# A change to a kernel

A Trainium2 kernel in Tile for eight cores. Each change is traced through the code before it is run; then its result is given, and at the end why.

## The reference

~~~python
import jax, jax.numpy as jnp
from jax import lax
import numpy as np
D_MODEL = 1024
BATCH = 1
SEQ = 2048
DEPTH = 1
HEAD_DIM = 64
N_Q_HEADS = 8
N_KV_HEADS = 2
GROUP = N_Q_HEADS // N_KV_HEADS
ATTN_WIDTH = N_Q_HEADS * HEAD_DIM
KV_WIDTH = N_KV_HEADS * HEAD_DIM
WINDOW = 128
BLOCK = 128
ROT_DIM = HEAD_DIM // 4
ROPE_THETA = 500000.0
CONV_WIDTH = D_MODEL - ATTN_WIDTH
CONV_K = 3
MIX_WIDTH = ATTN_WIDTH + CONV_WIDTH
IN_SPLITS = [ATTN_WIDTH, KV_WIDTH, KV_WIDTH, ATTN_WIDTH,
             CONV_WIDTH, CONV_WIDTH, CONV_WIDTH, CONV_WIDTH]
IN_WIDTH = sum(IN_SPLITS)
EPS = 1e-5
kernel_name = "hybrid_swa_sink_shortconv_block"
def rms_norm(x, g):
    xf = x.astype(jnp.float32)
    y = xf * lax.rsqrt(jnp.mean(xf * xf, axis=-1, keepdims=True) + EPS)
    return (y * g.astype(jnp.float32)).astype(x.dtype)
def partial_rope(t, pos):
    half = ROT_DIM // 2
    inv_freq = ROPE_THETA ** (-jnp.arange(0, ROT_DIM, 2, dtype=jnp.float32) / ROT_DIM)
    ang = pos.astype(jnp.float32)[:, None] * inv_freq[None, :]
    cos = jnp.cos(ang)[None, :, None, :]
    sin = jnp.sin(ang)[None, :, None, :]
    rot = t[..., :ROT_DIM].astype(jnp.float32)
    x1, x2 = rot[..., :half], rot[..., half:]
    r = jnp.concatenate([x1 * cos - x2 * sin, x2 * cos + x1 * sin], axis=-1)
    return jnp.concatenate([r.astype(t.dtype), t[..., ROT_DIM:]], axis=-1)
def sliding_window_sink_attention(q, k, v, sinks):
    B, S, _, D = q.shape
    nb = S // BLOCK
    qb = q.reshape(B, nb, BLOCK, N_KV_HEADS, GROUP, D)
    kb = k.reshape(B, nb, BLOCK, N_KV_HEADS, D)
    vb = v.reshape(B, nb, BLOCK, N_KV_HEADS, D)
    pad = ((0, 0), (1, 0), (0, 0), (0, 0), (0, 0))
    kk = jnp.concatenate([jnp.pad(kb, pad)[:, :-1], kb], axis=2)
    vv = jnp.concatenate([jnp.pad(vb, pad)[:, :-1], vb], axis=2)
    scale = 1.0 / np.sqrt(D)
    s = jnp.einsum('bnqkgd,bnskd->bnkgqs', qb, kk,
                   preferred_element_type=jnp.float32) * scale
    qi = jnp.arange(BLOCK)[:, None]
    kj = jnp.arange(2 * BLOCK)[None, :]
    delta = qi + BLOCK - kj
    band = (delta >= 0) & (delta < WINDOW)
    valid = (jnp.arange(nb)[:, None] * BLOCK + kj - BLOCK) >= 0
    mask = (band[None] & valid[:, None, :])[None, :, None, None]
    s = jnp.where(mask, s, -jnp.inf)
    sink = sinks.astype(jnp.float32).reshape(N_KV_HEADS, GROUP)[None, None, :, :, None, None]
    m = jnp.maximum(jnp.max(s, axis=-1, keepdims=True), sink)
    p = jnp.exp(s - m)
    denom = jnp.sum(p, axis=-1, keepdims=True) + jnp.exp(sink - m)
    prob = (p / denom).astype(v.dtype)
    o = jnp.einsum('bnkgqs,bnskd->bnqkgd', prob, vv,
                   preferred_element_type=jnp.float32)
    return o.reshape(B, S, N_Q_HEADS * D).astype(q.dtype)
def causal_short_conv(u, w):
    S = u.shape[1]
    up = jnp.pad(u, ((0, 0), (CONV_K - 1, 0), (0, 0)))
    y = w[0] * up[:, 0:S]
    for j in range(1, CONV_K):
        y = y + w[j] * up[:, j:j + S]
    return y
def setup_float32(seed: int = 0) -> dict:
    key = jax.random.key(0)
    ks = jax.random.split(key, 8)
    f32 = jnp.float32
    x = jax.random.normal(ks[0], (BATCH, SEQ, D_MODEL), f32)
    norm_g = 1.0 + 0.02 * jax.random.normal(ks[1], (D_MODEL,), f32)
    w_in = jax.random.normal(ks[2], (D_MODEL, IN_WIDTH), f32) * D_MODEL ** -0.5
    sinks = 0.5 * jax.random.normal(ks[3], (N_Q_HEADS,), f32)
    conv_w = jax.random.normal(ks[4], (CONV_K, CONV_WIDTH), f32) * CONV_K ** -0.5
    w_out = jax.random.normal(ks[5], (MIX_WIDTH, D_MODEL), f32) * MIX_WIDTH ** -0.5
    final_g = 1.0 + 0.02 * jax.random.normal(ks[6], (D_MODEL,), f32)
    return {"x": x, "norm_g": norm_g, "w_in": w_in, "sinks": sinks,
            "conv_w": conv_w, "w_out": w_out, "final_g": final_g}
def reference_float32(x, norm_g, w_in, sinks, conv_w, w_out, final_g):
    B, S, _ = x.shape
    pos = jnp.arange(S, dtype=jnp.int32)
    h = x
    for _ in range(DEPTH):
        xn = rms_norm(h, norm_g)
        proj = jnp.einsum('bsd,de->bse', xn, w_in)
        offs = list(np.cumsum(IN_SPLITS)[:-1])
        q, k, v, g_attn, b_gate, c_gate, h_in, g_conv = jnp.split(proj, offs, axis=-1)
        q = partial_rope(q.reshape(B, S, N_Q_HEADS, HEAD_DIM), pos)
        k = partial_rope(k.reshape(B, S, N_KV_HEADS, HEAD_DIM), pos)
        v = v.reshape(B, S, N_KV_HEADS, HEAD_DIM)
        attn = sliding_window_sink_attention(q, k, v, sinks)
        y_attn = attn * jax.nn.silu(g_attn)
        y_conv = b_gate * causal_short_conv(c_gate * h_in, conv_w)
        y_conv = y_conv * jax.nn.silu(g_conv)
        mix = jnp.concatenate([y_attn, y_conv], axis=-1)
        h = h + jnp.einsum('bse,ed->bsd', mix, w_out)
    return rms_norm(h, final_g)
_drawn_inputs = setup_float32
def setup_float32(seed=0):
    import zlib
    import numpy as np
    out = dict(_drawn_inputs(seed))
    spreads = {}
    factors = {'norm_g': 3.397, 'sinks': 64.0, 'final_g': 7.503}
    for name, (base, spread) in spreads.items():
        noise = np.random.default_rng([zlib.crc32(name.encode()), seed]).standard_normal(out[name].shape)
        drawn = base * np.exp(spread * noise) if base else spread * noise
        out[name] = __import__('jax').numpy.asarray(drawn.astype(out[name].dtype))
    for name, factor in factors.items():
        out[name] = (out[name] * factor).astype(out[name].dtype)
    return out
def setup_inputs():
    return {k: jnp.asarray(v).astype(jnp.bfloat16) for k, v in setup_float32(0).items()}
def reference(**inputs):
    out = reference_float32(**{k: v.astype(jnp.float32) for k, v in inputs.items()})
    return jax.tree.map(lambda v: v.astype(jnp.bfloat16), out)
~~~

## The kernel

This version passes the check below.

~~~python
import numpy as np
import ml_dtypes
from contextlib import ExitStack
from concourse import bass, mybir
from concourse.libnrt import PhysicalAddress, logical_to_physical_core_id
from concourse.replica_groups import get_dma_mask_from_physical
BF = mybir.dt.bfloat16
F32 = mybir.dt.float32
ALU = mybir.AluOpType
ACT = mybir.ActivationFunctionType
ET = mybir.EngineType
SEQ, D, NCORE = 2048, 1024, 8
TOK = SEQ // NCORE
KC = D // 128
QC, KCOL, VC, GA, BG, CG, HI, GC = 0, 512, 640, 768, 1280, 1792, 2304, 2816
EPS = 1e-5
NEG = -1e30
def input_shard_spec():
    return {"x": (None, ("core_a", "core_b", "hbm"), None)}
def _tables():
    freq = 500000.0 ** (-np.arange(0, 16, 2, dtype=np.float32) / 16.0)
    rope = np.zeros((NCORE, 128, 2, TOK), np.float32)
    flag = np.ones((NCORE, 128, 1), np.float32)
    flag[0] = 0.0
    for c in range(NCORE):
        pos = (c * TOK + np.arange(TOK)).astype(np.float32)
        ang = pos[None, :] * freq[:, None].astype(np.float32)
        rope[c, :, 0, :] = 1.0
        for h in range(2):
            rope[c, h * 64 : h * 64 + 8, 0] = np.cos(ang)
            rope[c, h * 64 + 8 : h * 64 + 16, 0] = np.cos(ang)
            rope[c, h * 64 : h * 64 + 8, 1] = -np.sin(ang)
            rope[c, h * 64 + 8 : h * 64 + 16, 1] = np.sin(ang)
    quads = (np.arange(128)[:, None] % 32 == np.arange(128)[None, :] % 32).astype(np.float32)
    return rope, flag, quads
def _phys(rank_base, rank):
    return logical_to_physical_core_id(rank_base + rank)
def _route(arm, dst_rank, engines=16):
    base = arm.logical - arm.logical % 8
    dst = _phys(base, dst_rank)
    mask = get_dma_mask_from_physical(int(arm) % 128, dst)
    bits = [b for b in range(16) if mask >> b & 1][:engines]
    pa = PhysicalAddress.from_phys(dst, node_id=arm.node_id_4)
    return dict(pid=pa.pnc, routing_id=pa.rid, dma_engine_mask=sum(1 << b for b in bits))
def _sent_by(arm, src_rank):
    base = arm.logical - arm.logical % 8
    full = bin(get_dma_mask_from_physical(_phys(base, src_rank), int(arm) % 128)).count("1")
    return min(full, 8) if src_rank in FAR else full
NEAR, FAR = (0, 1, 2, 3), (4, 5, 6, 7)
def kernel(tc, ins, outs):
    nc = tc.nc
    x, w_in, w_out = ins["x"], ins["w_in"], ins["w_out"]
    norm_g, sinks, conv_w, final_g = ins["norm_g"], ins["sinks"], ins["conv_w"], ins["final_g"]
    xr = x.rearrange("o s d -> (o s) d")
    outr = outs[0].rearrange("o s d -> (o s) d")
    bf = ml_dtypes.bfloat16
    rope_np, flag_np, quad_np = _tables()
    rope_d = nc.inline_tensor(rope_np.astype(bf), name="ropetab")
    flag_d = nc.inline_tensor(flag_np, name="flagtab")
    quad_d = nc.inline_tensor(quad_np, name="quadtab")
    with ExitStack() as st:
        cst = st.enter_context(tc.tile_pool(name="cst", bufs=1))
        wk = st.enter_context(tc.tile_pool(name="wk", bufs=2))
        ps = st.enter_context(tc.tile_pool(name="ps", bufs=8, space=bass.MemoryType.PSUM))
        def bank(dt=F32):
            return ps.tile([128, 512 if dt == F32 else 1024], dt, name="bank", tag="bank")
        recv = [cst.tile([128, NCORE, D], BF, name=f"recv{t}") for t in range(2)]
        HB = cst.tile([128, 3, 128], BF, name="HB")
        UH = cst.tile([128, 4, 2], BF, name="UH")
        cc = st.enter_context(
            tc.collective(
                replica_groups=[list(range(8))],
                shared_outs=[recv[1][:], recv[0][:], HB[:], UH[:]],
                sems=14,
            )
        )
        S_KV, S_U = cc.sems[0], cc.sems[1]
        S_NEAR, S_FAR = cc.sems[2:8], cc.sems[8:14]
        ident = cst.tile([128, 128], BF, name="ident")
        nc.gpsimd.memset(ident[:], 1.0)
        nc.gpsimd.affine_select(
            out=ident[:], in_=ident[:], compare_op=ALU.is_equal, fill=0.0, base=0, pattern=[[-1, 128]],
            channel_multiplier=1,
        )
        pid = nc.gpsimd.partition_id()
        xs = [cst.tile([128, D], BF, name=f"x{t}") for t in range(2)]
        small = cst.tile([8, 128], BF, name="small")
        smallw = cst.tile([128, 128], BF, name="smallw")
        nc.vector.memset(smallw[:], 0.0)
        nc.scalar.dma_start(out=small[:], in_=norm_g.rearrange("(k p) -> k p", p=128))
        nc.sync.dma_start(out=xs[1][:], in_=xr[128:256, :])
        nc.sync.dma_start(out=xs[0][:], in_=xr[0:128, :])
        win = cst.tile([128, KC, 3328], BF, name="win")
        wv = w_in.rearrange("(k p) c -> p k c", p=128)
        flight = []
        def paced(i, depth):
            if len(flight) >= depth:
                tc.add_manual_dep(
                    i.ins, flight[-depth].ins.name,
                    mybir.DependencyInfo(mybir.DependencyClass.Sync, mybir.DependencyReason.DATA),
                    reason="pace",
                )
            flight.append(i)
        def after(i, j):
            tc.add_manual_dep(
                i.ins, j.ins.name,
                mybir.DependencyInfo(mybir.DependencyClass.NoSync, mybir.DependencyReason.DATA),
                reason="order",
            )
            return i
        def load_w(c0, n, depth=3):
            paced(nc.sync.dma_start(out=win[:, :, c0 : c0 + n], in_=wv[:, :, c0 : c0 + n]), depth)
        nc.sync.dma_start(out=win[:, 0:4, KCOL : KCOL + 256], in_=wv[:, 0:4, KCOL : KCOL + 256])
        paced(nc.sync.dma_start(out=win[:, 4:8, KCOL : KCOL + 256], in_=wv[:, 4:8, KCOL : KCOL + 256]), 3)
        rope = cst.tile([128, 2, TOK], BF, name="rope")
        nc.gpsimd.dma_start(out=rope[:], in_=rope_d[bass.ds(pid, 1)].rearrange("c p a f -> (c p) a f"))
        flag = cst.tile([128, 1], F32, name="flag")
        nc.gpsimd.dma_start(out=flag[:], in_=flag_d[bass.ds(pid, 1), :, :].rearrange("c p f -> (c p) f"))
        nc.sync.dma_start(out=win[:, 0:4, QC : QC + 256], in_=wv[:, 0:4, QC : QC + 256])
        paced(nc.sync.dma_start(out=win[:, 4:8, QC : QC + 256], in_=wv[:, 4:8, QC : QC + 256]), 3)
        load_w(QC + 256, 256)
        nc.sync.dma_start(out=smallw[0:12, :], in_=conv_w.rearrange("j (t p) -> (j t) p", p=128))
        load_w(GA, 256)
        snk = cst.tile([128, 8], BF, name="snk")
        nc.sync.dma_start(out=snk[:], in_=sinks.rearrange("(o h) -> o h", o=1).partition_broadcast(128))
        load_w(GA + 256, 256)
        for half in range(2):
            for base in (CG, HI):
                load_w(base + 256 * half, 256)
        for half in range(2):
            for base in (GC, BG):
                load_w(base + 256 * half, 256)
        gfin2 = cst.tile([128, 512], BF, name="gfin2")
        gfin4 = cst.tile([128, 256], BF, name="gfin4")
        quadm = cst.tile([128, 128], F32, name="quadm")
        wout = cst.tile([128, KC, D], BF, name="wout")
        nc.sync.dma_start(out=quadm[:], in_=quad_d[:, :])
        for hf in (2, 3, 0, 1):
            paced(nc.sync.dma_start(
                out=wout[:, 2 * hf : 2 * hf + 2, :],
                in_=w_out[256 * hf : 256 * hf + 256, :].rearrange("(t p) c -> p t c", p=128),
            ), 4)
        xres = [cst.tile([128, 512], BF, name=f"xres{i}") for i in range(2)]
        for i in range(2):
            for c in range(2):
                nc.sync.dma_start(
                    out=xres[i][c * 64 : c * 64 + 64, :],
                    in_=xr[128 + 64 * i : 192 + 64 * i, c * 512 : c * 512 + 512],
                )
        gf = final_g.rearrange("(o h) -> o h", o=1)
        for n, g in ((2, gfin2), (4, gfin4)):
            w, p = D // n, 128 // n
            for c in range(n):
                nc.sync.dma_start(out=g[c * p : c * p + p, :], in_=gf[:, c * w : c * w + w].partition_broadcast(p))
        warm = cst.tile([128, 512], BF, name="warm")
        nc.vector.memset(warm[:], 0.0)
        mhalf = cst.tile([128, 1], F32, name="mhalf")
        nc.gpsimd.memset(mhalf[:], -0.5)
        epsc = cst.tile([128, 1], F32, name="epsc")
        nc.gpsimd.memset(epsc[:], EPS)
        ones = cst.tile([128, 128], BF, name="ones")
        nc.vector.memset(ones[:], 1.0)
        tiny = cst.tile([128, 1], F32, name="tiny")
        mixT = cst.tile([128, KC, TOK], BF, name="mixT")
        xgT = cst.tile([128, 2, KC, 128], BF, name="xgT")
        xnT = cst.tile([128, KC, TOK], BF, name="xnT")
        KV = cst.tile([128, 2, 3, 128], BF, name="KV")
        qT = cst.tile([128, 4, TOK], BF, name="qT")
        sg = cst.tile([128, 4, TOK], BF, name="sg")
        U = cst.tile([128, 4, 2 + TOK], BF, name="U")
        Y = cst.tile([128, 4, TOK], BF, name="Y")
        us = cst.tile([128, 4, 2], BF, name="us")
        pcol = cst.tile([128, 8], F32, name="pcol")
        wtap = cst.tile([128, 2, 12], BF, name="wtap")
        nsnk = cst.tile([128, 8], F32, name="nsnk")
        psnk = cst.tile([128, 8], F32, name="psnk")
        msq = cst.tile([128, 2], F32, name="msq")
        rin = cst.tile([128, 2], F32, name="rin")
        nrin = cst.tile([128, 2], F32, name="nrin")
        hrin = cst.tile([128, 2], F32, name="hrin")
        rb = cst.tile([128, TOK], F32, name="rb")
        st.enter_context(tc.manual_schedule(engines={ET.PE, ET.DVE, ET.Activation}))
        def dummy(n):
            for _ in range(n):
                wb = bank()
                nc.tensor.matmul(wb[:], lhsT=warm[:, 0:128], rhs=warm[:], start=True, stop=True)
        nc.scalar.activation(tiny[:], ones[:, 0:1], ACT.Exp)
        dummy(5)
        tp0 = bank(BF)
        nc.tensor.transpose(tp0[:, 0:8], small[:], ident[0:8, 0:8])
        nc.vector.tensor_copy(pcol[:, 0:8], tp0[:, 0:8])
        SPLIT = {1: 4, 0: 5}
        tps = {}
        for t in (1, 0):
            for a, b in ((0, SPLIT[t]), (SPLIT[t], KC)):
                tp = tps[t, a] = bank(BF)
                for k in range(a, b):
                    nc.tensor.transpose(
                        tp[:, (k - a) * 128 : (k - a + 1) * 128], xs[t][:, k * 128 : (k + 1) * 128], ident[:]
                    )
        for t in (1, 0):
            junk = wk.tile([128, D], BF, name="junk", tag="junk", bufs=2)
            nc.scalar.activation(junk[:], xs[t][:], ACT.Square, scale=1.0 / 32, accum_out=msq[:, t : t + 1])
            nc.gpsimd.tensor_tensor(msq[:, t : t + 1], msq[:, t : t + 1], epsc[:], ALU.add)
            nc.gpsimd.tensor_tensor(rin[:, t : t + 1], msq[:, t : t + 1], mhalf[:], ALU.pow)
        for t, a, b in ((1, 0, 4), (1, 4, 8), (0, 0, 5)):
            nc.vector.tensor_tensor(
                xgT[:, t, a:b],
                tps[t, a][:, 0 : (b - a) * 128].rearrange("p (k c) -> p k c", k=b - a),
                pcol[:].unsqueeze(2)[:, a:b].to_broadcast([128, b - a, 128]),
                ALU.mult,
            )
        for k in range(5, KC):
            nc.scalar.activation(
                xgT[:, 0, k], tps[0, 5][:, (k - 5) * 128 : (k - 4) * 128], ACT.Copy, scale=pcol[:, k : k + 1]
            )
        def proj(o, c0, t0, t1):
            for k in range(KC):
                nc.tensor.matmul(
                    o, lhsT=win[:, k, c0 : c0 + 128], rhs=xnT[:, k, t0:t1], start=(k == 0), stop=(k == KC - 1)
                )
        def proj_raw(o, c0, t, k0, k1):
            for k in range(k0, k1):
                nc.tensor.matmul(
                    o, lhsT=win[:, k, c0 : c0 + 128], rhs=xgT[:, t, k], start=(k == 0), stop=(k == KC - 1)
                )
        shuf = [(i ^ 8) if i < 16 else i for i in range(32)]
        def rotate(raw, nj, t0, t1):
            n = nj * (t1 - t0)
            sh = wk.tile([128, 512], BF, name="sh", tag="sh", bufs=2)
            nc.vector.stream_shuffle(sh[:, 0:n], raw[:, 0:n], shuf)
            v = lambda a: a[:, 0:n].rearrange("p (j t) -> p j t", j=nj)
            tb = lambda i: rope[:, i : i + 1, t0:t1].to_broadcast([128, nj, t1 - t0])
            nc.vector.tensor_tensor(v(sh), v(sh), tb(1), ALU.mult)
            nc.vector.tensor_tensor(v(raw), v(raw), tb(0), ALU.mult)
            return sh
        def raw_tile():
            return wk.tile([128, 512], BF, name="raw", tag="raw", bufs=2)
        nc.gpsimd.tensor_scalar(hrin[:], rin[:], 0.5, None, ALU.mult)
        kp, vp, rp = bank(), bank(), bank()
        dg = cst.tile([128, 2, 2, 128], BF, name="dg")
        for t in (1, 0):
            nc.vector.tensor_scalar(dg[:, 0, t], ident[:], rin[:, t : t + 1], None, ALU.mult)
            nc.vector.scalar_tensor_tensor(
                dg[:, 1, t], ident[:], rin[:, t : t + 1], dg[:, 0, t], ALU.mult, ALU.subtract
            )
        for t in (1, 0):
            for k0, k1 in ((0, 4), (4, KC)) if t else ((0, KC),):
                o = slice(t * 128, (t + 1) * 128)
                for k in range(k0, k1):
                    nc.tensor.matmul(
                        kp[:, o], lhsT=win[:, k, KCOL : KCOL + 128], rhs=xgT[:, t, k], start=(k == 0), stop=(k == KC - 1)
                    )
                for k in range(k0, k1):
                    nc.tensor.matmul(
                        vp[:, o], lhsT=xgT[:, t, k], rhs=win[:, k, VC : VC + 128], start=(k == 0), stop=(k == KC - 1)
                    )
        def scale_sum(t):
            o = rp[:, t * 128 : t * 128 + 128]
            for i in range(2):
                nc.tensor.matmul(o, lhsT=ones[:], rhs=dg[:, i, t], start=(i == 0), stop=(i == 1))
            if t == 0:
                nc.scalar.copy(rb[:], rp[:, 0:TOK])
                for u in (1, 0):
                    nc.scalar.activation(
                        KV[:, u, 2, :], vp[:, u * 128 : (u + 1) * 128], ACT.Copy, scale=hrin[:, u : u + 1]
                    )
        def scale_x(eng, a, b):
            return eng.tensor_tensor(
                xnT[:, a:b, :].rearrange("p k (t c) -> p k t c", t=2),
                xgT[:, :, a:b].rearrange("p t k c -> p k t c"),
                rb[:].rearrange("p (t c) -> p t c", t=2).unsqueeze(1).to_broadcast([128, b - a, 2, 128]),
                ALU.mult,
            )
        qp = {1: bank(), 0: bank()}
        scale_sum(1)
        for j in range(4):
            for k0, k1 in ((0, 4), (4, KC)) if j == 0 else ((0, KC),):
                for t in (1, 0):
                    proj_raw(qp[t][:, j * 128 : (j + 1) * 128], QC + j * 128, t, k0, k1)
                if k1 == 4:
                    scale_sum(0)
        qraw = {}
        for t in (1, 0):
            qraw[t] = raw_tile()
            nc.scalar.activation(qraw[t][:], qp[t][:], ACT.Copy, scale=0.125)
        def query_rope(t):
            sh = rotate(qraw[t], 4, t * 128, t * 128 + 128)
            v = lambda a: a[:].rearrange("p (j t) -> p j t", j=4)
            nc.vector.tensor_tensor(qT[:, :, t * 128 : t * 128 + 128], v(qraw[t]), v(sh), ALU.add)
        raw = wk.tile([128, TOK], BF, name="kraw")
        nc.vector.tensor_tensor(raw[:], kp[:, 0:TOK], rb[:], ALU.mult)
        xn = scale_x(nc.gpsimd, 4, 8)
        scale_x(nc.vector, 0, 4)
        sh = rotate(raw, 1, 0, TOK)
        for z in range(2):
            p = slice(z * 64, z * 64 + 64)
            nc.vector.tensor_tensor(
                KV[p, :, z, :],
                raw[p, 0:TOK].rearrange("p (t c) -> p t c", t=2),
                sh[p, 0:TOK].rearrange("p (t c) -> p t c", t=2),
                ALU.add,
            )
        for z in range(2):
            p, o = slice(z * 64, z * 64 + 64), slice(64 - z * 64, 128 - z * 64)
            nc.vector.tensor_copy(KV[o, :, z, :], KV[p, :, z, :])
        for arm in tc.SwitchCoreId([ET.Pool]):
            cc.remote_dma(HB[:], KV[:, 1], remote_sem=S_KV, **_route(arm, (arm.logical + 1) % 8, 8))
        cc.wait_inc(S_KV, 8, acquire=[HB[:]])
        nc.gpsimd.tensor_scalar(nrin[:], rin[:], -1.0, None, ALU.mult)
        msame = cst.tile([128, 128], BF, name="msame")
        msameT = cst.tile([128, 128], BF, name="msameT")
        for m, sign in ((msame, 1), (msameT, -1)):
            nc.gpsimd.memset(m[:], 1.0)
            nc.gpsimd.affine_select(
                out=m[:], in_=m[:], compare_op=ALU.is_ge, fill=0.0, base=0, pattern=[[-sign, 128]],
                channel_multiplier=sign,
            )
        VP = cst.tile([128, 128], BF, name="VP")
        VD = cst.tile([128, 2, 128], BF, name="VD")
        after(nc.gpsimd.tensor_tensor(VD[:, 1], KV[:, 1, 2], KV[:, 0, 2], ALU.subtract), xn)
        nc.gpsimd.tensor_scalar(VP[:], HB[:, 2], flag[:], None, ALU.mult)
        nc.gpsimd.tensor_tensor(VD[:, 0], KV[:, 0, 2], VP[:], ALU.subtract)
        fneg = cst.tile([128, 1], F32, name="fneg")
        after(nc.gpsimd.tensor_scalar(fneg[:], flag[:], -NEG, NEG, ALU.mult, ALU.add), xn)
        query_rope(1)
        tpw = bank(BF)
        nc.tensor.transpose(tpw[:, 0:128], smallw[:], ident[:])
        nc.vector.tensor_scalar(wtap[:, 1], tpw[:, 0:12], 0.5, None, ALU.mult)
        nc.vector.tensor_copy(wtap[:, 0], tpw[:, 0:12])
        nc.vector.tensor_scalar(nsnk[:], snk[:], -1.0, None, ALU.mult)
        nc.vector.tensor_copy(psnk[:], snk[:])
        query_rope(0)
        gp = {1: bank(), 0: bank()}
        def gate_mm(j):
            for t in (1, 0):
                for jj in (j, j + 1):
                    proj(gp[t][:, jj * 128 : (jj + 1) * 128], GA + jj * 128, t * 128, t * 128 + 128)
        gth = {}
        def gate_tanh(t):
            gth[t] = wk.tile([128, 512], BF, name="th", tag="th", bufs=2)
            nc.scalar.activation(gth[t][:], gp[t][:], ACT.Tanh, scale=0.5)
        def gate_attn(t):
            v = lambda a: a[:].rearrange("p (j t) -> p j t", j=4)
            nc.vector.scalar_tensor_tensor(
                sg[:, :, t * 128 : t * 128 + 128], v(gth[t]), 1.0, v(gp[t]), ALU.add, ALU.mult
            )
        class Att:
            pass
        att = []
        for t in range(2):
            a = Att()
            a.sb = {}
            a.PT = {}
            a.rmax = cst.tile([128, 8], F32, name=f"rmax{t}")
            a.nm = cst.tile([128, 8], F32, name=f"nm{t}")
            a.es = cst.tile([128, 8], F32, name=f"es{t}")
            a.den = cst.tile([128, 8], F32, name=f"den{t}")
            a.rden = cst.tile([128, 8], F32, name=f"rden{t}")
            a.sm = cst.tile([128, 8, 128], F32, name=f"sm{t}")
            a.P = cst.tile([128, 8, 128], BF, name=f"P{t}")
            a.PT = cst.tile([128, 2, 2, 4, 128], BF, name=f"PT{t}")
            att.append(a)
        def scores_mm(t, g):
            sb = att[t].sb[g] = [bank() for z in range(2)]
            for i in range(2):
                for z in range(2):
                    p = slice(z * 64, z * 64 + 64)
                    q = qT[p, 2 * g + i, t * 128 : (t + 1) * 128]
                    o = sb[z][:, i * 256 : i * 256 + 256]
                    if t == 1:
                        nc.tensor.matmul(
                            o.rearrange("p (b s) -> p b s", b=2), lhsT=q, rhs=KV[p, :, g, :], start=True, stop=True
                        )
                    else:
                        nc.tensor.matmul(o[:, 0:128], lhsT=q, rhs=HB[p, g, :], start=True, stop=True)
                        nc.tensor.matmul(o[:, 128:256], lhsT=q, rhs=KV[p, 0, g, :], start=True, stop=True)
        def heads(t, g, z):
            return att[t].sm[:, 4 * g : 4 * g + 4].rearrange("p (i z) k -> p z i k", z=2)[:, z]
        def scores_copy(t, g):
            for z in range(2):
                sb = att[t].sb[g][z][:].rearrange("p (i k) -> p i k", i=2)[:, :, 0:128]
                if t == 1:
                    nc.scalar.copy(heads(t, g, z), sb)
                else:
                    nc.scalar.activation(heads(t, g, z), sb, ACT.Identity, bias=fneg[:])
        def scores_max(t, g):
            a = att[t]
            for z in range(2):
                nc.vector.copy_predicated(
                    heads(t, g, z),
                    msame[:].bitcast(mybir.dt.uint16).unsqueeze(1).to_broadcast([128, 2, 128]),
                    a.sb[g][z][:].rearrange("p (i k) -> p i k", i=2)[:, :, 128:256],
                )
            nc.vector.tensor_reduce(
                a.rmax[:, 4 * g : 4 * g + 4], a.sm[:, 4 * g : 4 * g + 4], mybir.AxisListType.X, ALU.max
            )
            hs = slice(4 * g, 4 * g + 4)
            nc.vector.scalar_tensor_tensor(
                a.nm[:, hs], a.rmax[:, hs], nrin[:, t : t + 1], nsnk[:, hs], ALU.mult, ALU.min
            )
            nc.vector.tensor_tensor(a.es[:, hs], a.nm[:, hs], psnk[:, hs], ALU.add)
        def scores_exp(t, g, js=range(4)):
            a = att[t]
            for j in js:
                h = 4 * g + j
                nc.scalar.activation(
                    a.P[:, h, :], a.sm[:, h, :], ACT.Exp, bias=a.nm[:, h : h + 1], scale=rin[:, t : t + 1],
                    accum_out=a.den[:, h : h + 1],
                )
            if g == 1 and js[-1] == 3:
                nc.scalar.activation(a.es[:], a.es[:], ACT.Exp)
        def denom(t):
            a = att[t]
            nc.vector.tensor_tensor(a.den[:], a.den[:], a.es[:], ALU.add)
        def rdenom(t):
            a = att[t]
            nc.vector.reciprocal(a.rden[:], a.den[:])
            for g in range(2):
                p, hs = a.P[:, 4 * g : 4 * g + 4], slice(4 * g, 4 * g + 4)
                nc.gpsimd.tensor_tensor(p, p, a.rden[:, hs].unsqueeze(2).to_broadcast([128, 4, 128]), ALU.mult)
        def probs_T(t, g, eng):
            a = att[t]
            tp = bank(F32 if t == 0 else BF)
            for j in range(4):
                o = slice(j * 128, j * 128 + 128)
                if t == 1:
                    nc.tensor.transpose(tp[:, o], a.P[:, g * 4 + j], ident[:])
                else:
                    for z in range(0, 128, 64):
                        nc.tensor.matmul(
                            tp[z : z + 64, o], lhsT=a.P[:, g * 4 + j, z : z + 64], rhs=ident[:], start=True, stop=True
                        )
            def evac():
                nc.scalar.copy(a.PT[:, 0, g], tp[:, 0:512].rearrange("p (j q) -> p j q", j=4))
            def split():
                return eng.tensor_tensor(
                    a.PT[:, 1, g], a.PT[:, 0, g], msameT[:].unsqueeze(1).to_broadcast([128, 4, 128]), ALU.mult
                )
            return evac, split
        def attend(t):
            a = att[t]
            op = bank()
            for g in range(2):
                for b in range(2):
                    for z in range(2):
                        v = (VD[:, t] if b else VP if t == 0 else KV[:, 0, 2])[:, g * 64 : g * 64 + 64]
                        nc.tensor.matmul(
                            op[z * 64 : z * 64 + 64, g * 256 : g * 256 + 256],
                            lhsT=v,
                            rhs=a.PT[:, b, g].rearrange("p (i z) q -> p z i q", z=2)[:, z],
                            start=(b == 0),
                            stop=(b == 1),
                        )
            nc.vector.tensor_tensor(
                mixT[:, 0:4, t * 128 : (t + 1) * 128], op[:].rearrange("p (j q) -> p j q", j=4),
                sg[:, :, t * 128 : (t + 1) * 128], ALU.mult,
            )
        SPAN = [(0, 126), (126, 256)]
        def conv_in(e, t, n=1):
            t0, t1 = SPAN[t]
            w = t1 - t0
            cp = bank()
            for a, base in ((0, CG), (1, HI)):
                for i in range(n):
                    o = (a * n + i) * w
                    proj(cp[:, o : o + w], base + (e + i) * 128, t0, t1)
            v = cp[:, 0 : 2 * n * w].rearrange("p (a i c) -> p a i c", a=2, i=n)
            cs = wk.tile([128, n, w], BF, name="cs", tag=f"cs{t}", bufs=4 // n)
            nc.scalar.copy(cs[:], v[:, 0])
            def mul():
                nc.vector.tensor_tensor(U[:, e : e + n, 2 + t0 : 2 + t1], v[:, 1], cs[:], ALU.mult)
            return mul
        Y1 = cst.tile([128, 4, 128], BF, name="Y1")
        Y2 = cst.tile([128, 4, 128], BF, name="Y2")
        def tap(t, j, n):
            return wtap[:, t, 4 * j : 4 * j + 4].unsqueeze(2).to_broadcast([128, 4, n])
        def conv_taps01(t):
            a, b = (128, 256) if t else (2, 128)
            nc.gpsimd.tensor_tensor(Y[:, :, a:b], U[:, :, a:b], tap(t, 0, b - a), ALU.mult)
            return nc.gpsimd.tensor_tensor(Y1[:, :, 0 : b - a], U[:, :, a + 1 : b + 1], tap(t, 1, b - a), ALU.mult)
        def conv_tap2_mul(t, eng):
            a, b = (128, 256) if t else (2, 128)
            return eng.tensor_tensor(Y2[:, :, 0 : b - a], U[:, :, a + 2 : b + 2], tap(t, 2, b - a), ALU.mult)
        def conv_tap2_add(t):
            a, b = (128, 256) if t else (2, 128)
            nc.vector.tensor_tensor(Y[:, :, a:b], Y[:, :, a:b], Y1[:, :, 0 : b - a], ALU.add)
            nc.vector.tensor_tensor(Y[:, :, a:b], Y[:, :, a:b], Y2[:, :, 0 : b - a], ALU.add)
        def conv_edge():
            after(nc.gpsimd.tensor_scalar(U[:, :, 0:2], UH[:], flag[:], None, ALU.mult), owned)
            acc = wk.tile([128, 4, 2], F32, name="acc")
            tmp = wk.tile([128, 4, 2], F32, name="tmp")
            w = lambda j: tap(0, j, 2)
            nc.gpsimd.tensor_tensor(acc[:], U[:, :, 0:2], w(0), ALU.mult)
            nc.gpsimd.tensor_tensor(tmp[:], U[:, :, 1:3], w(1), ALU.mult)
            nc.gpsimd.tensor_tensor(acc[:], acc[:], tmp[:], ALU.add)
            nc.gpsimd.tensor_tensor(tmp[:], U[:, :, 2:4], w(2), ALU.mult)
            nc.gpsimd.tensor_tensor(Y[:, :, 0:2], acc[:], tmp[:], ALU.add)
        def conv_gate(es, t0, t1, mid=None):
            n, m = t1 - t0, len(es)
            gc, gb = bank(), bank()
            view = lambda a: a[:, 0 : m * n].rearrange("p (i c) -> p i c", i=m)
            for i, e in enumerate(es):
                proj(gc[:, i * n : i * n + n], GC + e * 128, t0, t1)
                if mid:
                    mid()
            sc = wk.tile([128, m, n], BF, name="sc", tag="sc", bufs=2)
            th = wk.tile([128, m, n], BF, name="thc", tag="thc", bufs=2)
            nc.scalar.activation(th[:], view(gc), ACT.Tanh, scale=0.5)
            def silu():
                nc.vector.scalar_tensor_tensor(sc[:], th[:], 1.0, view(gc), ALU.add, ALU.mult)
            def taps():
                nc.vector.tensor_tensor(sc[:], sc[:], Y[:, es[0] : es[-1] + 1, t0:t1], ALU.mult)
            def last():
                for i, e in enumerate(es):
                    proj(gb[:, i * n : i * n + n], BG + e * 128, t0, t1)
                nc.vector.tensor_tensor(mixT[:, 4 + es[0] : 5 + es[-1], t0:t1], view(gb), sc[:], ALU.mult)
            return silu, taps, last
        sc0 = cst.tile([128, 4, 128], BF, name="sc0")
        def late_silu(mid):
            gc = bank()
            for e in range(4):
                for k in range(KC):
                    if e == 2 and k == 2:
                        r = mid()
                    nc.tensor.matmul(
                        gc[:, e * 128 : e * 128 + 128], lhsT=win[:, k, GC + e * 128 : GC + e * 128 + 128],
                        rhs=xnT[:, k, 0:128], start=(k == 0), stop=(k == KC - 1),
                    )
            nc.scalar.activation(sc0[:], gc[:].rearrange("p (i c) -> p i c", i=4), ACT.Silu)
            return r
        def late_b(t0, t1):
            gb, n = bank(), t1 - t0
            for e in range(4):
                proj(gb[:, e * n : e * n + n], BG + e * 128, t0, t1)
            view = gb[:, 0 : 4 * n].rearrange("p (i c) -> p i c", i=4)
            for a in range(0, n, 32):
                nc.vector.tensor_tensor(
                    mixT[:, 4:8, t0 + a : t0 + a + 32], view[:, :, a : a + 32], sc0[:, :, t0 + a : t0 + a + 32], ALU.mult
                )
        PIECES = [(128, 64, 2), (192, 64, 2), (0, 32, 4), (32, 32, 4), (64, 32, 4), (96, 32, 4)]
        def landing(i, ranks):
            t0, n, _ = PIECES[i]
            return recv[t0 // 128][t0 % 128 : t0 % 128 + n, ranks, :]
        def rows(i):
            t0, n, _ = PIECES[i]
            return outr.rearrange("(r p) d -> p r d", p=TOK)[t0 : t0 + n]
        def exchange(*sends):
            for arm in tc.SwitchCoreId([ET.Pool]):
                rank = arm.logical % 8
                for i, y in sends if rank else ():
                    n, w = PIECES[i][1:]
                    sem = S_NEAR[i] if rank in NEAR else S_FAR[i]
                    r = _route(arm, 0, 16 if rank in NEAR else 8)
                    pieces = []
                    for c in range(w):
                        cols = slice(c * D // w, (c + 1) * D // w)
                        dst = bass.Dst(
                            landing(i, rank)[:, cols], rid=r["routing_id"], pnc=r["pid"], write_sem=sem.sem
                        )
                        pieces.append(([y[c * n : c * n + n, :]], [dst]))
                    cc.remote_dma_fused(
                        [bass.RemoteDMATransfer(dma_engine_mask=r["dma_engine_mask"], pieces=pieces)]
                    )
        def store(i):
            for arm in tc.SwitchCoreId([ET.Pool, ET.SP]):
                if arm.logical % 8 == 0:
                    for ranks, sem in ((NEAR, S_NEAR[i]), (FAR, S_FAR[i])):
                        sl = slice(ranks[0], ranks[-1] + 1)
                        cc.wait_entry_barrier(synchronizes=[])
                        cc.wait_inc(sem, sum(_sent_by(arm, r) for r in ranks if r), acquire=[landing(i, sl)])
                        nc.sync.dma_start(out=rows(i)[:, sl, :], in_=landing(i, sl))
        def output_mm(i, ob, k0, k1, order=None):
            t0, n, w = PIECES[i]
            f = D // w
            first, last = (order[0], order[-1]) if order else (0 if i < 2 else -1, KC - 1)
            order = order or range(k0, k1)
            for k in order:
                for c in range(w):
                    cols = slice(c * f, c * f + f)
                    if k < 0:
                        l, rh = ident[:, t0 % 128 : t0 % 128 + n], xs[t0 // 128][:, cols]
                    else:
                        l, rh = mixT[:, k, t0 : t0 + n], wout[:, k, cols]
                    nc.tensor.matmul(
                        ob[c * n : c * n + n, 0:f], lhsT=l, rhs=rh, start=(k == first), stop=(k == last)
                    )
        def output_sq(i, ob):
            f = D // PIECES[i][2]
            if i < 2:
                h = wk.tile([128, 512], F32, name="h", tag="h", bufs=2)
                nc.vector.tensor_tensor(h[:], ob[:], xres[i][:], ALU.add)
                ob = h
            jk = wk.tile([128, 512], BF, name="junk3", tag="junk", bufs=2)
            s = wk.tile([128, 1], F32, name="s")
            nc.scalar.activation(jk[:, 0:f], ob[:, 0:f], ACT.Square, scale=1.0 / 32, accum_out=s[:])
            return ob, s
        def output_z(i, ob):
            f = D // PIECES[i][2]
            z = wk.tile([128, 512], BF, name="z", tag="z", bufs=2)
            nc.vector.tensor_tensor(z[:, 0:f], ob[:, 0:f], (gfin2 if f == 512 else gfin4)[:], ALU.mult)
            return z
        def output_rms(i, ob, s):
            sw, ms = wk.tile([128, 1], F32, name="sw"), wk.tile([128, 1], F32, name="ms")
            for c in (0, 64):
                nc.vector.tensor_copy(sw[c : c + 64], s[64 - c : 128 - c])
            nc.vector.scalar_tensor_tensor(ms[:], s[:], EPS, sw[:], ALU.add, ALU.add)
            r = wk.tile([128, 1], F32, name="rout")
            nc.gpsimd.tensor_tensor(r[:], ms[:], mhalf[:], ALU.pow)
            return r
        def output_std(i, ob, s):
            pb = bank()
            for c in range(0, 128, 32):
                nc.tensor.matmul(pb[c : c + 32, 0:1], lhsT=quadm[:, c : c + 32], rhs=s[:], start=True, stop=True)
            r = wk.tile([128, 1], F32, name="std")
            nc.scalar.activation(r[:], pb[:, 0:1], ACT.Sqrt, bias=epsc[:])
            z = output_z(i, ob)
            nc.vector.reciprocal(r[:], r[:])
            return z, r
        def output_y(i, z, r):
            w = PIECES[i][2]
            y = cst.tile([128, D // w], BF, name=f"y{i}")
            nc.vector.tensor_scalar(y[:], z[:, 0 : D // w], r[:], None, ALU.mult)
            return y
        def own_rows(i, y, copy, groups=None):
            n, w = PIECES[i][1:]
            f = D // w
            for c in groups or range(w):
                r = copy(landing(i, 0)[:, c * f : c * f + f], y[c * n : c * n + n, :])
            return r
        gate_mm(0)
        scores_mm(1, 0)
        scores_mm(1, 1)
        scores_copy(1, 0)
        scores_copy(1, 1)
        gate_mm(2)
        scores_max(1, 0)
        gate_tanh(1)
        scores_exp(1, 0)
        gate_tanh(0)
        u0, u1 = conv_in(0, 1), conv_in(1, 1)
        gate_attn(1)
        scores_max(1, 1)
        gate_attn(0)
        scores_exp(1, 1)
        u0()
        u1()
        v01 = conv_in(0, 0, 2)
        scores_mm(0, 0)
        scores_mm(0, 1)
        denom(1)
        rdenom(1)
        v01()
        scores_copy(0, 0)
        scores_copy(0, 1)
        scores_max(0, 0)
        u2, u3 = conv_in(2, 1), conv_in(3, 1)
        u2()
        u3()
        nc.vector.tensor_copy(us[:], U[:, :, TOK : TOK + 2])
        tapped = conv_taps01(1)
        for arm in tc.SwitchCoreId([ET.Pool]):
            cc.remote_dma(UH[:], us[:], remote_sem=S_U, **_route(arm, (arm.logical + 1) % 8, 8))
        cc.wait_inc(S_U, 8, acquire=[UH[:]])
        scores_max(0, 1)
        pt = []
        def probs1():
            pt.append(probs_T(1, len(pt), nc.gpsimd))
            if len(pt) == 1:
                pt[0][0]()
                scores_exp(0, 0, (0, 1))
        g01 = conv_gate((0, 1), 128, 256, probs1)
        pt[1][0]()
        for _, split in pt:
            after(split(), tapped)
        scores_exp(0, 0, (2, 3))
        conv_tap2_mul(1, nc.vector)
        g01[0]()
        conv_tap2_add(1)
        g01[1]()
        g01[2]()
        scores_exp(0, 1, (0, 1))
        g23 = conv_gate((2, 3), 128, 256)
        scores_exp(0, 1, (2, 3))
        g23[0]()
        denom(0)
        g23[1]()
        rdenom(0)
        g23[2]()
        v23 = conv_in(2, 0, 2)
        nc.scalar.activation(tiny[:], ones[:, 0:1], ACT.Silu)
        attend(1)
        v23()
        conv_taps01(0)
        b0 = bank()
        output_mm(0, b0, 0, KC, (4, 5, 6, 7, 0, 1, 2, 3))
        pt = probs_T(0, 0, nc.vector), probs_T(0, 1, nc.vector)
        pt[0][0]()
        o0 = output_sq(0, b0)
        pt[1][0]()
        z0 = output_z(0, o0[0])
        b1 = bank()
        output_mm(1, b1, 0, 4)
        r0 = output_rms(0, *o0)
        pt[0][1]()
        pt[1][1]()
        y0 = output_y(0, z0, r0)
        exchange((0, y0))
        owned = own_rows(0, y0, nc.gpsimd.tensor_copy, (0,))
        own_rows(0, y0, nc.scalar.copy, (1,))
        conv_edge()
        output_mm(1, b1, 4, KC)
        o1 = output_sq(1, b1)
        attend(0)
        store(0)
        r1 = late_silu(lambda: (output_z(1, o1[0]), output_rms(1, *o1)))
        conv_tap2_mul(0, nc.vector)
        nc.scalar.activation(tiny[:], ones[:, 0:1], ACT.Sqrt)
        y1 = output_y(1, *r1)
        conv_tap2_add(0)
        exchange((1, y1))
        own_rows(1, y1, nc.gpsimd.tensor_copy)
        nc.vector.tensor_tensor(sc0[:], sc0[:], Y[:, :, 0:128], ALU.mult)
        store(1)
        late_b(0, 96)
        b2, b3, b4, b5 = bank(), bank(), bank(), bank()
        output_mm(2, b2, -1, KC)
        o2 = output_sq(2, b2)
        output_mm(3, b3, -1, 4)
        r2 = output_std(2, *o2)
        y2 = output_y(2, *r2)
        output_mm(3, b3, 4, KC)
        o3 = output_sq(3, b3)
        own_rows(2, y2, nc.scalar.copy, (0,))
        own_rows(2, y2, nc.vector.tensor_copy, (1, 2, 3))
        output_mm(4, b4, -1, 5)
        r3 = output_std(3, *o3)
        y3 = output_y(3, *r3)
        output_mm(4, b4, 5, KC)
        o4 = output_sq(4, b4)
        own_rows(3, y3, nc.scalar.copy, (0,))
        own_rows(3, y3, nc.vector.tensor_copy, (1, 2, 3))
        late_b(96, 128)
        output_mm(5, b5, -1, 1)
        r4 = output_std(4, *o4)
        y4 = output_y(4, *r4)
        output_mm(5, b5, 1, KC)
        o5 = output_sq(5, b5)
        own_rows(4, y4, nc.vector.tensor_copy, (1, 2, 3))
        r5 = output_std(5, *o5)
        own_rows(4, y4, nc.scalar.copy, (0,))
        y5 = output_y(5, *r5)
        own_rows(5, y5, nc.scalar.copy, (0, 1))
        own_rows(5, y5, nc.vector.tensor_copy, (2, 3))
        exchange((2, y2), (3, y3), (4, y4), (5, y5))
        for i in (2, 3, 4, 5):
            store(i)
~~~

## The check

Each version is built for the chip and then run in the instruction-level simulator with its race detector on. The run must end, and the outputs must be finite and agree with the reference within bounds. A version can fail by a data race, a semaphore race, a deadlock, NaN or inf, wrong values, a read of memory that it has not written, or a refusal by the build. The simulator fills memory that was never written with NaN and refuses most reads of bytes that still belong to an earlier tile. Tile gives a tile its slot at its first write; tiles of one tag take their slots in the order in which the code first writes them, while other ready work may be reordered; a deadlock over slots is found when the kernel is built. The race detector takes semaphore waits and drains, with what follows from them, as order. Queue order serves between TensorE's matmuls and transposes, except in the row-tile case below; on another engine it does not order a compute instruction's write after an earlier compute instruction's read, whatever the distance. It also counts as data races, when nothing orders them, two engines on one PSUM bank and 32-partition quadrant, reads included; two matmuls from different row tiles of one tiling mode into one bank and quadrant; and two Pool instructions in which different Q7 cores both read or both write the same 16 partitions, the cores being counted from each operand's start partition. A wait on an engine's compute instruction covers its earlier compute instructions. Most reads of SBUF or PSUM bytes last written under another tensor's name are refused, padding included.

## Change 1, to the kernel above

~~~diff
--- before.py
+++ after.py
@@ -471,23 +471,20 @@
             def mul():
                 nc.vector.tensor_tensor(U[:, e : e + n, 2 + t0 : 2 + t1], v[:, 1], cs[:], ALU.mult)
             return mul
-        Y1 = cst.tile([128, 4, 128], BF, name="Y1")
-        Y2 = cst.tile([128, 4, 128], BF, name="Y2")
+        Y1 = [cst.tile([128, 4, 128], BF, name=f"Y1{t}") for t in range(2)]
+        Y2 = [cst.tile([128, 4, 128], BF, name=f"Y2{t}") for t in range(2)]
         def tap(t, j, n):
             return wtap[:, t, 4 * j : 4 * j + 4].unsqueeze(2).to_broadcast([128, 4, n])
-        def conv_taps01(t):
+        def conv_tap(t, j, eng, e0=0, e1=4):
             a, b = (128, 256) if t else (2, 128)
-            nc.gpsimd.tensor_tensor(Y[:, :, a:b], U[:, :, a:b], tap(t, 0, b - a), ALU.mult)
-            return nc.gpsimd.tensor_tensor(Y1[:, :, 0 : b - a], U[:, :, a + 1 : b + 1], tap(t, 1, b - a), ALU.mult)
-        def conv_tap2_mul(t, eng):
+            out = (Y[:, e0:e1, a:b], Y1[t][:, e0:e1, 0 : b - a], Y2[t][:, e0:e1, 0 : b - a])[j]
+            w = wtap[:, t, 4 * j + e0 : 4 * j + e1].unsqueeze(2).to_broadcast([128, e1 - e0, b - a])
+            return eng.tensor_tensor(out, U[:, e0:e1, a + j : b + j], w, ALU.mult)
+        def conv_add(t, tap):
             a, b = (128, 256) if t else (2, 128)
-            return eng.tensor_tensor(Y2[:, :, 0 : b - a], U[:, :, a + 2 : b + 2], tap(t, 2, b - a), ALU.mult)
-        def conv_tap2_add(t):
-            a, b = (128, 256) if t else (2, 128)
-            nc.vector.tensor_tensor(Y[:, :, a:b], Y[:, :, a:b], Y1[:, :, 0 : b - a], ALU.add)
-            nc.vector.tensor_tensor(Y[:, :, a:b], Y[:, :, a:b], Y2[:, :, 0 : b - a], ALU.add)
-        def conv_edge():
-            after(nc.gpsimd.tensor_scalar(U[:, :, 0:2], UH[:], flag[:], None, ALU.mult), owned)
+            nc.vector.tensor_tensor(Y[:, :, a:b], Y[:, :, a:b], tap[t][:, :, 0 : b - a], ALU.add)
+        def conv_edge(prev):
+            after(nc.gpsimd.tensor_scalar(U[:, :, 0:2], UH[:], flag[:], None, ALU.mult), prev)
             acc = wk.tile([128, 4, 2], F32, name="acc")
             tmp = wk.tile([128, 4, 2], F32, name="tmp")
             w = lambda j: tap(0, j, 2)
@@ -517,18 +514,11 @@
                 nc.vector.tensor_tensor(mixT[:, 4 + es[0] : 5 + es[-1], t0:t1], view(gb), sc[:], ALU.mult)
             return silu, taps, last
         sc0 = cst.tile([128, 4, 128], BF, name="sc0")
-        def late_silu(mid):
+        def late_silu():
             gc = bank()
             for e in range(4):
-                for k in range(KC):
-                    if e == 2 and k == 2:
-                        r = mid()
-                    nc.tensor.matmul(
-                        gc[:, e * 128 : e * 128 + 128], lhsT=win[:, k, GC + e * 128 : GC + e * 128 + 128],
-                        rhs=xnT[:, k, 0:128], start=(k == 0), stop=(k == KC - 1),
-                    )
+                proj(gc[:, e * 128 : e * 128 + 128], GC + e * 128, 0, 128)
             nc.scalar.activation(sc0[:], gc[:].rearrange("p (i c) -> p i c", i=4), ACT.Silu)
-            return r
         def late_b(t0, t1):
             gb, n = bank(), t1 - t0
             for e in range(4):
@@ -658,7 +648,8 @@
         u2()
         u3()
         nc.vector.tensor_copy(us[:], U[:, :, TOK : TOK + 2])
-        tapped = conv_taps01(1)
+        conv_tap(1, 0, nc.gpsimd)
+        tapped = conv_tap(1, 1, nc.gpsimd)
         for arm in tc.SwitchCoreId([ET.Pool]):
             cc.remote_dma(UH[:], us[:], remote_sem=S_U, **_route(arm, (arm.logical + 1) % 8, 8))
         cc.wait_inc(S_U, 8, acquire=[UH[:]])
@@ -672,11 +663,14 @@
         g01 = conv_gate((0, 1), 128, 256, probs1)
         pt[1][0]()
         for _, split in pt:
-            after(split(), tapped)
+            tapped = after(split(), tapped)
+        for j in range(2):
+            after(conv_tap(0, j, nc.gpsimd, 0, 2), tapped)
         scores_exp(0, 0, (2, 3))
-        conv_tap2_mul(1, nc.vector)
+        conv_tap(1, 2, nc.vector)
         g01[0]()
-        conv_tap2_add(1)
+        conv_add(1, Y1)
+        conv_add(1, Y2)
         g01[1]()
         g01[2]()
         scores_exp(0, 1, (0, 1))
@@ -691,7 +685,9 @@
         nc.scalar.activation(tiny[:], ones[:, 0:1], ACT.Silu)
         attend(1)
         v23()
-        conv_taps01(0)
+        conv_tap(0, 2, nc.vector)
+        conv_tap(0, 1, nc.vector, 2, 4)
+        conv_edge(conv_tap(0, 0, nc.gpsimd, 2, 4))
         b0 = bank()
         output_mm(0, b0, 0, KC, (4, 5, 6, 7, 0, 1, 2, 3))
         pt = probs_T(0, 0, nc.vector), probs_T(0, 1, nc.vector)
@@ -706,18 +702,19 @@
         pt[1][1]()
         y0 = output_y(0, z0, r0)
         exchange((0, y0))
-        owned = own_rows(0, y0, nc.gpsimd.tensor_copy, (0,))
+        own_rows(0, y0, nc.gpsimd.tensor_copy, (0,))
         own_rows(0, y0, nc.scalar.copy, (1,))
-        conv_edge()
         output_mm(1, b1, 4, KC)
         o1 = output_sq(1, b1)
         attend(0)
         store(0)
-        r1 = late_silu(lambda: (output_z(1, o1[0]), output_rms(1, *o1)))
-        conv_tap2_mul(0, nc.vector)
+        r1 = output_rms(1, *o1)
+        conv_add(0, Y1)
+        z1 = output_z(1, o1[0])
+        late_silu()
         nc.scalar.activation(tiny[:], ones[:, 0:1], ACT.Sqrt)
-        y1 = output_y(1, *r1)
-        conv_tap2_add(0)
+        y1 = output_y(1, z1, r1)
+        conv_add(0, Y2)
         exchange((1, y1))
         own_rows(1, y1, nc.gpsimd.tensor_copy)
         nc.vector.tensor_tensor(sc0[:], sc0[:], Y[:, :, 0:128], ALU.mult)
~~~

### Trace

1. The hunks in order.
   - (a) `Y1`, `Y2` become lists of two `[128, 4, 128]` BF tiles, one per t.
   - (b) `conv_taps01`, `conv_tap2_mul` and `conv_tap2_add` become `conv_tap(t, j, eng, e0, e1)` and `conv_add(t, tap)`. `conv_edge` takes `prev` in place of `owned`.
   - (c) `late_silu` loses `mid` and uses `proj`.
   - (d) Block 1 taps 0 and 1 go through `conv_tap`.
   - (e) `tapped` is chained through the two splits, and two Pool taps of block 0 follow for e 0:2.
   - (f) Block 1 tap 2 and its adds use the new names.
   - (g) After `v23()`: DVE tap 2, DVE tap 1 for e 2:4, Pool tap 0 for e 2:4, and `conv_edge` moved up.
   - (h) `owned` is dropped. `output_rms(1)`, `conv_add(0, Y1)` and `output_z(1)` now precede `late_silu()`; `conv_add(0, Y2)` follows `y1`.

2. Space. Each `Y1`/`Y2` tile is 4·128·2 = 1024 bytes per partition, so growth is 2048 bytes. The large constants (recv 32768, win 53248, wout 16384, att about 20480, the rest) come to about 171 KB, and the wk tags to about 22 KB. That is near 190 KiB against the 208 KiB the Trainium skill's SBUF page gives as usable. Room remains.

3. Names. Does `conv_add(t, tap)` hide the function `tap`? Its parameter is the list `Y1` or `Y2`, and `tap[t][:, :, 0 : b - a]` indexes that list. `conv_edge` has no such parameter, so `w = lambda j: tap(0, j, 2)` still finds the function. `owned` has no reader left. `split` and `conv_tap` both return instructions, and `after` returns `i`, so `tapped` and `prev` are instructions.

4. Indices of `conv_tap`. For t = 0, a, b = 2, 128, so width is 126. j = 0 reads U columns 2:128, j = 1 reads 3:129, j = 2 reads 4:130. For t = 1 the reads are 128:256, 129:257, 130:258. U is 258 wide. These equal the removed slices. Weights for j = 1, e0 = 2, e1 = 4 are `wtap[:, 0, 6:8]`, matching the (j t) layout of `conv_w`. The broadcast shape is `[128, 2, 126]`, equal to the output slice.

5. Do the early Pool taps in (e) read columns of U not yet written? They read e 0:2, columns 2:129. `v01()` wrote e 0:2, columns 2:128, and `u0()`, `u1()` wrote columns 128:258 for e 0 and 1. All three are earlier in the code, so the tracked read-after-write covers both parts, and none of the columns is unwritten.

6. The same question for (g). Tap 2 reads all e, columns 4:130. e 2:4, columns 2:128 come from `v23()` directly above, and columns 128 and 129 from `u2()`, `u3()`. DVE tap 1 and Pool tap 0 for e 2:4 read 3:129 and 2:128, likewise after `v23()`. On DVE, queue order alone would not make the read after `v23()` safe; the dependency is on tile U, which Tile gives a semaphore.

7. Coverage of block 0 before the adds. Y columns 2:128: Pool writes e 0:2 in (e) and e 2:4 in (g). Y1[0]: Pool writes e 0:2, DVE writes e 2:4. Y2[0]: DVE writes all e. Y columns 0:2 come from `conv_edge`. Then `conv_add(0, Y1)` and `conv_add(0, Y2)` run on DVE before `nc.vector.tensor_tensor(sc0[:], sc0[:], Y[:, :, 0:128], ALU.mult)`. Every tap enters once, in the old order of summing. Block 1 gets both adds before `g01[1]()`.

8. Can block 0's early writes hit data of block 1 still in use? With one `Y1` and `Y2`, the early block 0 taps would overwrite products awaiting `conv_add(1, ...)`. With `Y1[0]` and `Y1[1]` the bytes are separate. In Y, block 0 is columns 2:128 and block 1 is 128:256, also disjoint. If Tile tracked Y more coarsely, DVE's `conv_add(1, Y1)` would wait for Pool's earlier-coded tap, which needs only `v01`, `wtap` and the splits; the splits need ACT evacuations coded earlier. No cycle arises.

9. `conv_edge` moved: which waits did it have? It reads UH, acquired by `cc.wait_inc(S_U, 8, acquire=[UH[:]])`, still far above. It writes U columns 0:2, which no tap reads (lowest is 2), and reads up to column 3, e 0:4, written by `v01` and `v23`. The old edge to `owned` was NoSync on Pool and guarded no bytes. `acc` and `tmp` appear once each, and their inner read/write chain is unchanged and tracked by tile.

10. Could Pool now block for ever on UH? The send `cc.remote_dma(UH[:], us[:], ...)` needs `us`, which needs the U tails from `u0` to `u3`, which need xnT and win only. Nothing behind `conv_edge` on any core's Pool queue feeds that send. `exchange((0, y0))` and the store waits come after in the code, and another core's send does not need them. The ring therefore completes.

11. Pool Q7 rule. All new Pool operands start at partition 0, as do `conv_edge`'s. Core k works on the same 16 partitions in each, so no new cross-core overlap appears. `own_rows(1, ...)` with its shifted partitions is unchanged and still comes after the taps and `conv_edge` in the code.

12. Operand legality. New DVE taps have two SBUF inputs, U and wtap, both from partition 0, so the different-quadrant hang in the Trainium skill's VectorE page does not arise. Pool taps touch only SBUF, no PSUM.

13. `late_silu`. `proj(gc[...], GC + e * 128, 0, 128)` issues the same eight matmuls per e, with start at k = 0 and stop at k = 7. The removed `mid` held only `output_z` and `output_rms`, which take no bank. Bank first writes stay in the order: attend(0), gc, gb, b2. The order in which tiles take the 8 slots is unchanged. b1 is freed by the `h` add in `output_sq(1)`.

14. The reordered tail. `r1 = output_rms(1, *o1)` gives the `rout` tile; `z1 = output_z(1, o1[0])` reads `h`; `output_y(1, z1, r1)` has the right arguments where `*r1` formerly unpacked a pair. Tags z, sw, ms, rout still see index 0 then 1 with two slots each. On DVE, `conv_add(0, Y1)` waits for Pool taps that need nothing later on DVE: `v23` and `prev` lie above. Pool's `pow` for `r1` needs `ms`, which sits before `conv_add` on DVE. No loop of waits forms.

15. Weighing. No fault was found on any place changed. The riskiest new access is Pool's early write of block 0 products while block 1's are pending, closed by the lists `Y1 = [... for t in range(2)]` and the disjoint Y columns. Next is the earlier wait on UH, closed by the send's independence from later Pool work. The forecast is that the version passes.

Verdict before the run: it passes the check (chance of passing: 88 in 100).

### Result

The version passed the check.

## Why change 1 passed

A near version gave wrong values:

~~~text
AssertionError: relative error 5.779976e-01 > 2e-2
assert 0.5779975660074085 < 0.02
~~~

From that version to this one:

~~~diff
--- before.py
+++ after.py
@@ -472,16 +472,16 @@
                 nc.vector.tensor_tensor(U[:, e : e + n, 2 + t0 : 2 + t1], v[:, 1], cs[:], ALU.mult)
             return mul
-        Y1 = cst.tile([128, 4, 128], BF, name="Y1")
-        Y2 = cst.tile([128, 4, 128], BF, name="Y2")
+        Y1 = [cst.tile([128, 4, 128], BF, name=f"Y1{t}") for t in range(2)]
+        Y2 = [cst.tile([128, 4, 128], BF, name=f"Y2{t}") for t in range(2)]
         def tap(t, j, n):
             return wtap[:, t, 4 * j : 4 * j + 4].unsqueeze(2).to_broadcast([128, 4, n])
         def conv_tap(t, j, eng, e0=0, e1=4):
             a, b = (128, 256) if t else (2, 128)
-            out = (Y[:, e0:e1, a:b], Y1[:, e0:e1, 0 : b - a], Y2[:, e0:e1, 0 : b - a])[j]
+            out = (Y[:, e0:e1, a:b], Y1[t][:, e0:e1, 0 : b - a], Y2[t][:, e0:e1, 0 : b - a])[j]
             w = wtap[:, t, 4 * j + e0 : 4 * j + e1].unsqueeze(2).to_broadcast([128, e1 - e0, b - a])
             return eng.tensor_tensor(out, U[:, e0:e1, a + j : b + j], w, ALU.mult)
         def conv_add(t, tap):
             a, b = (128, 256) if t else (2, 128)
-            nc.vector.tensor_tensor(Y[:, :, a:b], Y[:, :, a:b], tap[:, :, 0 : b - a], ALU.add)
+            nc.vector.tensor_tensor(Y[:, :, a:b], Y[:, :, a:b], tap[t][:, :, 0 : b - a], ALU.add)
         def conv_edge(prev):
             after(nc.gpsimd.tensor_scalar(U[:, :, 0:2], UH[:], flag[:], None, ALU.mult), prev)
~~~

The easiest place to break is the pair of Pool taps hoisted above block 1's adds: `for j in range(2): after(conv_tap(0, j, nc.gpsimd, 0, 2), tapped)` is coded before `conv_add(1, Y1)`. The j = 1 trip writes block 0's products to `Y1[0][:, 0:2, 0:126]`, while block 1's tap 1 products in `Y1[1]` have not yet been added. `f"Y1{t}"` with `Y1[t]` and `tap[t]` keeps the two apart.

The near version has one `Y1`. There the write lands on e 0:2, columns 0:126, of block 1's products, and `conv_add(1, Y1)`, coded later, reads block 0's. Tile preserves the order in which the code writes and reads a tile, so the overwrite is fully synchronised: no race, no NaN, only a wrong convolution for half of the channels of tokens 128 to 253 of every core. That fits the finite error 0.578 against 2e-2.

The rule comes from the code: a buffer's later contents replace earlier ones still wanted. In the kernel before the change, `conv_taps01(0)` came after `conv_tap2_add(1)`, so one buffer sufficed. `Y2` needed no split, since `conv_tap(0, 2, nc.vector)` still follows `conv_add(1, Y2)`. The j = 0 trip writes `Y` columns 2:128, apart from block 1's 128:256.

On a chip. No chip run of this version is shown, and a pass in the simulator leaves that open.

The trace in hindsight. Step 8 decided it, naming the overwrite that the near version shows. Its "With one `Y1` and `Y2`" is too wide: the hoisted taps are j = 0 and 1, so only `Y1` is hit. Its "needs only `v01`, `wtap` and the splits" holds for the j = 0 tap, the one that writes `Y`; the j = 1 tap also reads U column 128, written by `u0()` and `u1()`, which the step leaves out. Step 10's "need xnT and win only" is false: the `us` copy stands on DVE behind `scores_max(0, 0)`, whose scores read `HB`, so it also needs the first ring's arrival. Both extra needs are coded earlier, so the conclusions stand. The passing run settles the doubts about UH, bank order and space. Step 2's total rested partly on "the rest", a rough sum that recounts to about the same.

To carry over. When a producer is hoisted above the last reader of a shared scratch tile, check in code order whose values that reader now gets: Tile orders the accesses but does not keep the earlier contents.
